# A change to a kernel

A Trainium2 kernel in raw Bass. Each change is traced through the code before it is run; then its result is given, and at the end why.

## The inputs

From the reference program:

~~~python
D_MODEL = 1024
BATCH = 1
SEQ = 512
DEPTH = 1
HEAD_DIM = 64
N_ATTN_HEADS = 8
ATTN_WIDTH = N_ATTN_HEADS * HEAD_DIM
N_RWKV_HEADS = 8
RWKV_WIDTH = N_RWKV_HEADS * HEAD_DIM
MIX_WIDTH = ATTN_WIDTH + RWKV_WIDTH
RWKV_DECAY_LORA = 32
RWKV_AAA_LORA = 32
RWKV_GATE_LORA = 96
RWKV_SHIFT_WIDTH = 3 * RWKV_WIDTH + RWKV_DECAY_LORA + RWKV_AAA_LORA + RWKV_GATE_LORA
IN_PROJ_WIDTH = 3 * ATTN_WIDTH + RWKV_SHIFT_WIDTH
RWKV_DECAY_SCALE = math.exp(-0.5)
RWKV_GN_EPS = HEAD_DIM * 1e-5
MOBA_BLOCK = 256
MOBA_TOPK = 3
MOBA_QCHUNK = 32
N_EXPERTS = 32
TOP_K = 4
D_EXPERT = D_MODEL
SWIGLU_LIMIT = 7.0
SWIGLU_ALPHA = 1.702
MOE_BLOCK = 256
NORM_EPS = 1e-6
NEG_INF = -1e30
kernel_name = "hymba_moba_rwkv7_gptoss_moe_block"
_drawn_inputs = setup_inputs
def setup_inputs(seed: int = 0) -> dict:
    key = jax.random.key(seed)
    ks = jax.random.split(key, 32)
    L, D, E, F = DEPTH, D_MODEL, N_EXPERTS, D_EXPERT
    nrm = lambda k, shape, s: jax.random.normal(k, shape, jnp.float32) * s
    return {
        "x": nrm(ks[0], (BATCH, SEQ, D), 1.0),
        "norm_mix_g": 1.0 + nrm(ks[1], (L, D), 0.05),
        "w_in": nrm(ks[2], (L, D, IN_PROJ_WIDTH), D ** -0.5),
        "attn_norm_g": 1.0 + nrm(ks[3], (L, ATTN_WIDTH), 0.05),
        "rwkv_mu": jax.random.uniform(ks[4], (L, RWKV_SHIFT_WIDTH), jnp.float32),
        "rwkv_w0": nrm(ks[5], (L, RWKV_WIDTH), 0.5),
        "rwkv_w2": nrm(ks[6], (L, RWKV_DECAY_LORA, RWKV_WIDTH), 0.1),
        "rwkv_a0": nrm(ks[7], (L, RWKV_WIDTH), 0.1),
        "rwkv_a2": nrm(ks[8], (L, RWKV_AAA_LORA, RWKV_WIDTH), 0.1),
        "rwkv_g2": nrm(ks[9], (L, RWKV_GATE_LORA, RWKV_WIDTH), RWKV_GATE_LORA ** -0.5),
        "rwkv_k_k": 0.85 + nrm(ks[10], (L, RWKV_WIDTH), 0.05),
        "rwkv_k_a": 1.0 + nrm(ks[11], (L, RWKV_WIDTH), 0.05),
        "rwkv_r_k": nrm(ks[12], (L, N_RWKV_HEADS, HEAD_DIM), 0.1),
        "rwkv_ln_g": 1.0 + nrm(ks[13], (L, RWKV_WIDTH), 0.05),
        "rwkv_ln_b": nrm(ks[14], (L, RWKV_WIDTH), 0.01),
        "w_out": nrm(ks[15], (L, MIX_WIDTH, D), MIX_WIDTH ** -0.5),
        "norm_ffn_g": 1.0 + nrm(ks[16], (L, D), 0.05),
        "w_router": nrm(ks[17], (L, D, E), D ** -0.5),
        "b_router": nrm(ks[18], (L, E), 0.01),
        "moe_w_gate": nrm(ks[19], (L, E, D, F), D ** -0.5),
        "moe_b_gate": nrm(ks[20], (L, E, F), 0.01),
        "moe_w_up": nrm(ks[21], (L, E, D, F), D ** -0.5),
        "moe_b_up": nrm(ks[22], (L, E, F), 0.01),
        "moe_w_down": nrm(ks[23], (L, E, F, D), F ** -0.5),
        "moe_b_down": nrm(ks[24], (L, E, D), 0.01),
        "norm_final_g": 1.0 + nrm(ks[25], (D,), 0.05),
    }
def setup_inputs(seed=0):
    import zlib
    import numpy as np
    out = dict(_drawn_inputs(seed))
    spreads = {}
    factors = {'rwkv_k_k': 15.085,
     'rwkv_ln_b': 5.495,
     'b_router': 2.725,
     'moe_b_gate': 8.0,
     'moe_b_up': 22.06,
     'moe_b_down': 8.0}
    for name, (base, spread) in spreads.items():
        noise = np.random.default_rng([zlib.crc32(name.encode()), seed]).standard_normal(out[name].shape)
        drawn = base * np.exp(spread * noise) if base else spread * noise
        out[name] = __import__('jax').numpy.asarray(drawn.astype(out[name].dtype))
    for name, factor in factors.items():
        out[name] = (out[name] * factor).astype(out[name].dtype)
    return out
~~~

## The kernel

This version passes the check below. Parts that the changes do not touch are left out, as marked.

~~~python
import math
from contextlib import ExitStack
import concourse.bass as bass
from concourse import mybir
def hymba_block(nc, t_in, out):
    F32, F32R, BF16 = mybir.dt.float32, mybir.dt.float32r, mybir.dt.bfloat16
    I32, U32 = mybir.dt.int32, mybir.dt.uint32
    ALU = mybir.AluOpType
    ACT = mybir.ActivationFunctionType
    AXX = mybir.AxisListType.X
    ds = bass.ds
    P = 128
    D, SEQ, HD = 1024, 512, 64
    TT = SEQ // P
    KT = D // P
    HP = 4
    CH = 64
    NE, TOPK = 32, 4
    NB = SEQ * TOPK // P + NE
    C = 1024
    NRAW, NHL = 6, 4
    IN_CH, OUT_CH = 26, 8
    MOE0 = IN_CH + OUT_CH
    PER = 24
    DECAY = math.exp(-0.5)
    EPS, GN_EPS = 1e-6, HD * 1e-5
    LIMIT, ALPHA = 7.0, 1.702
    SKIP = 1.0e6
    NBT = NB + 2
    MU, W0, A0, KK_, KA_, RK_, LNG, LNB, ATG = 0, 14, 18, 22, 26, 30, 34, 38, 42
    NPAR = 17
    x_d = t_in["x"][0]
    w_in_v = t_in["w_in"][0].rearrange("(p k) n -> p k n", k=KT)
    w_out_v = t_in["w_out"][0].rearrange("(c p) n -> p c n", p=P)
    wg_v = t_in["moe_w_gate"].rearrange("l e (p k) f -> (l e) p (k f)", k=KT)
# ... lines 36 to 38 left out
    def sb(name, shape, dt=F32, scope=None):
        return (scope or ctx).enter_context(nc.sbuf_tensor(name, shape, dt))
    def sem(name):
        return ctx.enter_context(nc.semaphore(name))
    with ctx:
        pair = [ctx.enter_context(nc.psum_tensor(f"banks{2 * i}_{2 * i + 1}", [P, 1024], F32)) for i in range(4)]
        bank = [pair[i // 2][:, (i % 2) * 512:(i % 2) * 512 + 512] for i in range(8)]
        H = sb("residual", [P, TT, D])
        raw = sb("w_raw", [P, NRAW, C])
        whi = sb("w_hi", [P, NHL, C], F32R)
        wlo = sb("w_lo", [P, NHL, C], F32R)
        biasb = sb("expert_bias_parts", [96, 3, D], BF16)
        ident = sb("ident", [P, P])
        ss = sb("sum_squares", [P, 3 * TT])
# ... lines 53 to 68 left out
        idx_y = sb("slot_pair", [P, NBT], I32)
        gates = sb("gates", [P, TT, TOPK])
        pre = ExitStack()
        par_rows = sb("param_rows", [48, P], scope=pre)
        par = sb("params", [P, 48], scope=pre)
        one_m_ka = sb("one_minus_k_a", [P, HP], scope=pre)
        g_mix = sb("norm_mix_g", [P, KT], scope=pre)
# ... lines 76 to 83 left out
        SCM = sb("scan_mult", [P, 8 * 65], scope=pre)
        RX = sb("r_shifted", [P, HP, 512], scope=pre)
        KX = sb("k_shifted", [P, HP, 512], scope=pre)
        VX = sb("v_shifted", [P, HP, 512], scope=pre)
        XL = sb("lora_shifted", [P, 2, 512], scope=pre)
        xs = sb("x_scaled", [P, 2, D], scope=pre)
        MA = xs[:, :, :].rearrange("p a (b t) -> p (a b) t", b=2)
        q_scope = ExitStack()
        QT = sb("qT", [P, HP, 512], scope=q_scope)
        KTT = sb("kT", [P, HP, 512], scope=q_scope)
        VA = sb("v_att", [P, TT, 512], scope=q_scope)
# ... lines 95 to 97 left out
        XR = sb("x_unshifted", [P, 2, 513], scope=a_scope)
        DF = sb("x_shift_diff", [P, 2, 512], scope=a_scope)
# ... lines 100 to 102 left out
        SC = sb("scores", [P, 2, 512], scope=q_scope)
        PR = sb("probs", [P, 2, 512], scope=q_scope)
        PRT = sb("probs_T", [P, 2, 512], scope=q_scope)
# ... lines 106 to 108 left out
        ON = sb("att_norm", [P, 8, HD], scope=q_scope)
        OSQ = sb("att_sq", [P, 8, HD], scope=q_scope)
# ... lines 111 to 114 left out
        KKN = sb("minus_kk", [P, HP, 512], scope=r_scope)
        BV = sb("b_vec", [P, HP, 512], scope=r_scope)
        CS = sb("decay_cumsum", [P, HP, 8, CH + 1], scope=r_scope)
        p_scope = ExitStack()
        SIG = sb("decay_sigmoid", [P, HP, 8, CH + 1], scope=p_scope)
        TL = sb("tanh_lora", [32, 512], scope=p_scope)
        AV = sb("a_vec", [P, HP, 512], scope=p_scope)
# ... lines 122 to 128 left out
        EI = sb("exp_neg_cs", [P, HP, 2, CH], scope=l_scope)
# ... lines 130 to 134 left out
        BP = sb("bonus_product", [P, HP, P], scope=l_scope)
# ... lines 136 to 138 left out
        AZ = sb("a_z0_rows", [P, 8, 2, CH], scope=l_scope)
# ... lines 140 to 142 left out
        UZ = sb("u_z_rows", [P, 2, 8, CH], scope=l_scope)
        R2 = sb("r2_T", [P, HP, P], scope=l_scope)
        SN = sb("state_sum", [P, HP, P], scope=l_scope)
        ST = sb("state_T", [P, HP, P], scope=l_scope)
# ... lines 147 to 151 left out
        G = sb("gate_T", [P, HP, 512], scope=o_scope)
# ... lines 153 to 164 left out
        LG = sb("logits", [P, TT, NE], scope=rt)
# ... lines 166 to 168 left out
        OH = sb("onehot", [P, TT, TOPK, NE], scope=rt)
        MB = sb("member", [P, TT, NE], BF16, scope=rt)
# ... lines 171 to 189 left out
        skipv = sb("slot_skip", [P, NBT], scope=rt)
        rt.close()
        mo = ctx.enter_context(ExitStack())
        XB = sb("x_block", [P, 2, D], scope=mo)
        xbh = [sb(f"x_block_T_hi{q}", [P, KT, P], F32R, scope=mo) for q in range(2)]
        xbl = [sb(f"x_block_T_lo{q}", [P, KT, P], F32R, scope=mo) for q in range(2)]
        now_x = [sb(f"gather_rows{q}", [P, 1], I32, scope=mo) for q in range(2)]
        now_y = sb("scatter_rows", [P, 1], I32, scope=mo)
        bsel = sb("bias_selector", [96, P], BF16, scope=mo)
        GT = sb("gate_act", [P, D], scope=mo)
        SG = sb("gate_sigmoid", [P, D], scope=mo)
        UP = sb("up_act", [P, D], scope=mo)
        HB = sb("h_block", [P, D], scope=mo)
        hbh = sb("h_block_T_hi", [P, KT, P], F32R, scope=mo)
        hbl = sb("h_block_T_lo", [P, KT, P], F32R, scope=mo)
        YB = sb("y_block", [P, D], scope=mo)
        YG = sb("y_pairs", [P, 2, TOPK, D], scope=mo)
        g_fin = sb("norm_final_g", [P, D], scope=mo)
        FO = sb("final_out", [P, 2, D], scope=mo)
        xn2_d = nc.dram_tensor("xn2_rows", (SEQ, D), F32, kind="Internal").ap()
        y_d = nc.dram_tensor("y_pair_rows", (SEQ * TOPK, D), F32, kind="Internal").ap()
        sems = {}
        def S(name):
            if name not in sems:
                sems[name] = ctx.enter_context(nc.semaphore(name))
            return sems[name]
        class Chain:
            def __init__(self, eng, name):
                self.eng, self.sem, self.base, self.n = eng, S(name), 0, 0
            def link(self, ins):
                self.n += 1
                ins.then_inc(self.sem, 1)
                self.eng.wait_ge(self.sem, self.base + self.n)
        raw_in = [S(f"raw_chunk_in_{i}") for i in range(NRAW)]
        hi_done, lo_done, w_used = S("hi_done"), S("lo_done"), S("weights_used")
        def load_chunk(sp, n, k, src, view=None):
            if not (isinstance(n, int) and n < NRAW):
                sp.wait_ge(lo_done, n - (NRAW - 1))
            dst = raw[:, k % NRAW, :] if view is None else view(raw[:, k % NRAW, :])
            sp.dma_start(dst, src).then_inc(raw_in[k % NRAW], 16)
        def make_hi(act, n, k, turn, width=C):
            act.wait_ge(raw_in[k % NRAW], 16 * (turn + 1))
            if not (isinstance(n, int) and n < NHL):
                act.wait_ge(w_used, n - (NHL - 1))
            act.activation(whi[:, k % NHL, 0:width], raw[:, k % NRAW, 0:width], ACT.Copy).then_inc(hi_done, 1)
        def make_lo(dve, n, k, width=C):
            dve.wait_ge(hi_done, n + 1)
            dve.tensor_tensor(wlo[:, k % NHL, 0:width], raw[:, k % NRAW, 0:width],
                              whi[:, k % NHL, 0:width].bitcast(F32), ALU.subtract).then_inc(lo_done, 1)
        def in_width(n):
            return C if n < 24 else 4 * 160
        def hi_range(act, a, b):
            for n in range(a, b):
                make_hi(act, n, n, n // NRAW, in_width(n) if n < IN_CH else C)
        def lo_range(dve, a, b):
            for n in range(a, b):
                make_lo(dve, n, n, in_width(n) if n < IN_CH else C)
        def three(pe, o, wh, wl, xh, xl, start, stop, w_moving):
            for t, (w, x) in enumerate(((wh, xh), (wh, xl), (wl, xh))):
                lhs, rhs = (x, w) if w_moving else (w, x)
                last = pe.matmul(o, lhs, rhs, start=start and t == 0, stop=stop and t == 2)
            return last
        def bc(ap, shape, axis):
            return ap.unsqueeze(axis).to_broadcast(shape)
        eye4 = bc(ident[:, :], [P, HP, P], 1)
        def tiles(ap, tt):
            return ap[:, :, ds(tt * P, P)]
        def tile_chunks(ap, tt):
            return ap.rearrange("p h (c t) -> p h c t", t=CH)[:, :, ds(tt * 2, 2), :]
        block = ctx.enter_context(nc.Block())
        @block.sync
        def _(sp):
            for tt in range(TT):
                sp.dma_start(H[:, tt, :], x_d[tt * P:(tt + 1) * P, :]).then_inc(S("x_in"), 16)
            for n in range(IN_CH):
                if n < 24:
                    g, q = n // 4, n % 4
                    load_chunk(sp, n, n, w_in_v[:, 2 * q:2 * q + 2, 512 * g:512 * g + 512],
                               lambda r: r.rearrange("p (k n) -> p k n", k=2))
                else:
                    q = n - 24
                    load_chunk(sp, n, n, w_in_v[:, 4 * q:4 * q + 4, 3072:3232],
                               lambda r: r[:, 0:640].rearrange("p (k n) -> p k n", k=4))
            for c in range(OUT_CH):
                load_chunk(sp, IN_CH + c, IN_CH + c, w_out_v[:, c, :])
            sp.wait_ge(S("state_written"), 2 * TT + 1)
            sp.wait_ge(S("rwkv_out"), TT)
            for tt in range(TT):
                sp.dma_start(H[:, tt, :], x_d[tt * P:(tt + 1) * P, :]).then_inc(S("x_again"), 16)
            sp.wait_ge(S("mix_added"), 8)
            sp.dma_start(g_ffn[:, :], t_in["norm_ffn_g"][0].partition_broadcast(P)).then_inc(S("g_ffn_in"), 16)
            for tt in range(TT):
                sp.wait_ge(S("xn2_ok"), tt + 1)
                sp.dma_start(xn2_d[tt * P:(tt + 1) * P, :], XN2[:, tt, :]).then_inc(S("xn2_stored"), 16)
            def chunk_src(w, e, c):
                return w[ds(e, 1), :, c * C:(c + 1) * C].rearrange("o p n -> (o p) n")
            sp.wait_ge(S("tables_ok"), 1)
            nb = sp.value_load(n_blk[0:1, 0:1], min_val=16, max_val=NB - 1)
            sp.wait_ge(S("xn2_stored"), 16 * TT)
            sp.dma_start(g_fin[:, :], t_in["norm_final_g"].partition_broadcast(P)).then_inc(S("g_fin_in"), 16)
            e0 = sp.value_load(blk_exp[0:1, 0:1], min_val=0, max_val=NE - 1)
            for c in range(8):
                load_chunk(sp, MOE0 + c, MOE0 + c, chunk_src(wg_v, e0, c))
            def block_loads(i):
                e = sp.value_load(blk_exp[0:1, ds(i, 1)], min_val=0, max_val=NE - 1)
                en = sp.value_load(blk_exp[0:1, ds(i + 1, 1)], min_val=0, max_val=NE - 1)
                base = MOE0 + 8 + i * PER
                for k, (w, ex) in enumerate(((wu_v, e), (wg_v, en), (wd_v, e))):
                    for c in range(8):
                        load_chunk(sp, base + (8 * k + c), MOE0 + 8 + 8 * k + c, chunk_src(w, ex, c))
            block_loads(0)
            block_loads(1)
            with sp.Fori(0, (NB - 2) // 2) as it:
# ... lines 303 to 313 left out
            for tt in range(TT):
                sp.wait_ge(S("final_ok"), tt + 1)
                sp.dma_start(out[0, tt * P:(tt + 1) * P, :], FO[:, tt % 2, :]).then_inc(S("out_stored"), 16)
                if tt < TT - 2:
                    sp.wait_ge(S("out_stored"), 16 * (tt + 1))
# ... lines 319 to 322 left out
        def _(pool):
            ch = Chain(pool, "pool_chain")
            pool.memset(par_rows[:, :], 0.0).then_inc(S("param_rows_zero"), 1)
            pool.memset(XR[:, :, 0:1], 0.0).then_inc(S("zero_columns"), 1)
            def keep(buf, view, pattern, base, cm, op, fill=0.0):
                ch.link(pool.affine_select(out=view, in_=view, compare_op=op, fill=fill, base=base,
                                           pattern=pattern, channel_multiplier=cm))
# ... lines 330 to 410 left out
            RKP = par[:, RK_:RK_ + HP]
# ... lines 412 to 437 left out
            def gather(j, q, links):
                ic.base, ic.n = links, 0
                ic.link(pool.tensor_copy(now_x[q][:, :], idx_x[:, ds(j, 1)]))
                pool.sem_inc(S("index_ready"), 1)
                pool.indirect_dma_start(
                    out=XB[:, q, :], out_offset=None, in_=xn2_d,
                    in_offset=bass.IndirectOffsetOnAxis(ap=now_x[q][:, :].bitcast(U32), axis=0),
                    bounds_check=last_x, oob_is_err=False).then_inc(S(f"xb_in{q}"), 16)
            def scatter(j, links):
                if not (isinstance(j, int) and j == 0):
                    pool.wait_ge(S("y_stored"), j * 16)
                ic.base, ic.n = links, 0
                ic.link(pool.tensor_copy(now_y[:, :], idx_y[:, ds(j, 1)]))
                pool.sem_inc(S("index_ready"), 1)
                pool.indirect_dma_start(
                    out=y_d, out_offset=bass.IndirectOffsetOnAxis(ap=now_y[:, :].bitcast(U32), axis=0),
                    in_=YB[:, :], in_offset=None,
                    bounds_check=last_y, oob_is_err=False).then_inc(S("y_stored"), 16)
            def select(j):
                pool.tensor_copy(bsel[:, :], expsel[:, ds(j, 1)].to_broadcast([96, P])).then_inc(S("bias_sel"), 1)
# ... lines 458 to 460 left out
            def block_pool(i, q, prev):
                pool.wait_ge(S("up_down_bias"), i + 1)
                pool.wait_ge(S("xT_ps"), i + 1)
                select(i + 1)
                gather(i + 2, q, 2 if prev is None else i * 2 + 1)
                if prev is not None:
                    pool.wait_ge(S("y_act"), i)
                    pool.wait_ge(S("y_dve"), i)
                    scatter(prev, i * 2 + 2)
# ... lines 470 to 486 left out
        def xT_hi(act, j, q):
            act.wait_ge(S("xT_ps"), j + 1)
            for b in range(2):
                ins = act.activation(xbh[q][:, 4 * b:4 * b + 4, :].rearrange("p k t -> p (k t)"), bank[6 + b], ACT.Copy)
            ins.then_inc(S("xT_hi"), 1)
        def y_act(act, i, prev):
            act.wait_ge(w_used, i * PER + (MOE0 + 8))
            if not (isinstance(prev, int) and prev == 0):
                act.wait_ge(S("y_stored"), prev * 16)
            act.activation(YB[:, 0:512], bank[4], ACT.Copy).then_inc(S("y_act"), 1)
        def block_act(act, i, q, prev):
            base = MOE0 + 8 + i * PER
            def hi(k):
                make_hi(act, base + k, MOE0 + 8 + k, i * (PER // NRAW) + (MOE0 + 8 + k) // NRAW)
            for k in range(2):
                hi(k)
            act.wait_ge(S("gate_ok"), i + 1)
            act.activation(SG[:, :], GT[:, :], ACT.Sigmoid, scale=ALPHA).then_inc(S("sigmoid_ok"), 1)
            for k in range(2, 4):
                hi(k)
            if prev is not None:
                y_act(act, i, prev)
            for k in range(4, 8):
                hi(k)
            xT_hi(act, i + 1, 1 - q)
            for k in range(8, 17):
                hi(k)
            act.wait_ge(S("hT_ps"), i + 1)
            for b in range(2):
                ins = act.activation(hbh[:, 4 * b:4 * b + 4, :].rearrange("p k t -> p (k t)"), bank[6 + b], ACT.Copy)
            ins.then_inc(S("hT_hi"), 1)
            for k in range(17, 24):
                hi(k)
        @block.scalar
        def _(act):
# ... lines 522 to 537 left out
            act.dma_start(par_rows[RK_:RK_ + 4, :], t_in["rwkv_r_k"][0].rearrange("(r a) c -> r (a c)", a=2))\
                .then_inc(S("params_in"), 16)
            act.wait_ge(S("x_in"), 64)
            for tt in range(TT):
                ins = act.activation(pair[tt][:, :], H[:, tt, :], ACT.Square, accum_out=ss[:, tt:tt + 1])
# ... lines 543 to 546 left out
            for k in range(KT):
                act.activation(xnh[:, k, :], bank[k], ACT.Copy, scale=g_mix[:, k:k + 1]).then_inc(S("xnh_ok"), 1)
            for g in range(7):
                b0 = (g % 2) * 4
                hi_range(act, 4 * g + 4, min(4 * g + 8, IN_CH + NHL))
                act.wait_ge(w_used, min(4 * g + 4, IN_CH))
                if g == 0:
                    for c in range(4):
                        ins = act.activation(QT[:, c, :], bank[b0 + c], ACT.Copy, scale=HD ** -0.5)
                    ins.then_inc(S("group0_out"), 1)
                elif g == 2:
                    for c in range(4):
                        ins = act.activation(VA[:, c, :], bank[b0 + c], ACT.Copy)
                    ins.then_inc(S("group2_out"), 1)
                elif g >= 3:
                    for c in range(4 if g < 6 else 2):
                        i = 4 * (g - 3) + c
# ... lines 564 to 569 left out
            for u in range(33):
# ... lines 571 to 577 left out
                if u >= 1:
# ... lines 579 to 581 left out
                    if v >= 2:
                        act.wait_ge(S("att_pv"), v - 1)
                    act.activation(PRT[:, v % 2, 0:nk], bank[2 + v % 2][:, 0:nk], ACT.Copy).then_inc(S("probsT_ok"), 1)
            act.wait_ge(S("att_done"), 1)
            act.activation(TL[:, :], XL[0:32, 0, :], ACT.Tanh)
# ... lines 587 to 599 left out
            with act.Fori(0, TT) as tt:
# ... lines 601 to 603 left out
                act.activation(EI[:, :, :, :], cs[:, :, :, 1:CH + 1], ACT.Exp, scale=DECAY).then_inc(S("exp_ok"), 1)
                act.activation(VSt[:, :, :], tiles(VX[:, :, :], tt), ACT.Copy).then_inc(S("v_tile"), 1)
                act.wait_ge(S("rows_ps"), tt + 1)
                act.activation(Bt[:, :], bank[1], ACT.Copy)
# ... lines 608 to 625 left out
            for h in range(HP):
                act.wait_ge(S("gate_ps"), h + 1)
                act.activation(G[:, h, :], bank[h], ACT.Copy).then_inc(S("gate_out"), 1)
            for c in range(4):
                act.activation(mxh[:, c, :], MA[:, c, :], ACT.Copy).then_inc(S("mix_hi_ok"), 1)
            for h in range(HP + 1):
                if h < HP:
# ... lines 633 to 636 left out
                if h >= 1:
                    act.wait_ge(S("gn_normed"), h)
                    act.activation(mxh[:, 3 + h, :], U1[:, (h - 1) % 2, :], ACT.Copy).then_inc(S("mix_hi_ok"), 1)
                if h < HP:
                    act.wait_ge(S("gn_var"), h + 1)
# ... lines 642 to 648 left out
            for k in range(0, KT, 2):
                act.activation(X2T[:, k, :], bank[k], ACT.Copy).then_inc(S("x2T_act"), 1)
            act.wait_ge(S("top_ok"), 1)
            for tt in range(TT):
# ... lines 653 to 658 left out
            for c in range(8):
                if c == 4:
                    xT_hi(act, 0, 0)
                make_hi(act, MOE0 + c, MOE0 + c, (MOE0 + c) // NRAW)
            block_act(act, 0, 0, None)
            block_act(act, 1, 1, 0)
            with act.Fori(0, (NB - 2) // 2) as it:
# ... lines 666 to 674 left out
        def xT_lo(dve, j, q):
            dve.wait_ge(S("xT_hi"), j + 1)
            for b in range(2):
                ins = dve.tensor_tensor(xbl[q][:, 4 * b:4 * b + 4, :].rearrange("p k t -> p (k t)"), bank[6 + b],
                                        xbh[q][:, 4 * b:4 * b + 4, :].rearrange("p k t -> p (k t)").bitcast(F32),
                                        ALU.subtract)
            ins.then_inc(S("xT_ok"), 1)
        def gate_part(dve, j):
            if isinstance(j, int) and j == 0:
                dve.wait_ge(w_used, MOE0 + 8)
            else:
                dve.wait_ge(w_used, j * PER + MOE0)
                dve.wait_ge(S("h_ok"), j)
            dve.tensor_scalar(GT[:, :], pair[0][:, :], LIMIT, None, ALU.min).then_inc(S("gate_ok"), 1)
        def y_dve(dve, i, prev):
            dve.wait_ge(w_used, i * PER + (MOE0 + 8))
            if not (isinstance(prev, int) and prev == 0):
                dve.wait_ge(S("y_stored"), prev * 16)
            dve.tensor_copy(YB[:, 512:1024], bank[5]).then_inc(S("y_dve"), 1)
        def block_dve(dve, i, q, prev):
            base = MOE0 + 8 + i * PER
            def lo(k):
                make_lo(dve, base + k, MOE0 + 8 + k)
            for k in range(3):
                lo(k)
            dve.wait_ge(S("sigmoid_ok"), i + 1)
            dve.tensor_tensor(GT[:, :], GT[:, :], SG[:, :], ALU.mult).then_inc(S("glu_ok"), 1)
            lo(3)
            if prev is not None:
                y_dve(dve, i, prev)
            for k in range(4, 8):
                lo(k)
            xT_lo(dve, i + 1, 1 - q)
            for k in range(8, 12):
                lo(k)
            dve.wait_ge(w_used, base + 8)
            dve.tensor_scalar(UP[:, :], pair[1][:, :], LIMIT, -LIMIT, ALU.min, ALU.max).then_inc(S("up_ok"), 1)
            dve.wait_ge(S("up_ok"), i + 1)
            dve.wait_ge(S("glu_ok"), i + 1)
            dve.scalar_tensor_tensor(HB[:, :], UP[:, :], 1.0, GT[:, :], ALU.add, ALU.mult).then_inc(S("h_ok"), 1)
            for k in range(12, 17):
                lo(k)
            dve.wait_ge(S("hT_hi"), i + 1)
            for b in range(2):
                ins = dve.tensor_tensor(hbl[:, 4 * b:4 * b + 4, :].rearrange("p k t -> p (k t)"), bank[6 + b],
                                        hbh[:, 4 * b:4 * b + 4, :].rearrange("p k t -> p (k t)").bitcast(F32),
                                        ALU.subtract)
            ins.then_inc(S("hT_ok"), 1)
            for k in range(17, 20):
                lo(k)
            gate_part(dve, i + 1)
            for k in range(20, 24):
                lo(k)
        @block.vector
        def _(dve):
# ... lines 730 to 737 left out
            for tt in range(TT):
                if tt >= 2:
                    dve.wait_ge(S("xT_first"), tt - 1)
                dve.tensor_scalar(xs[:, tt % 2, :], H[:, tt, :], rms[:, tt:tt + 1], None, ALU.mult).then_inc(S("xs_ok"), 1)
            for k in range(KT):
                dve.wait_ge(S("xnh_ok"), k + 1)
                dve.scalar_tensor_tensor(xnl[:, k, :], bank[k], g_mix[:, k:k + 1], xnh[:, k, :].bitcast(F32),
                                         ALU.mult, ALU.subtract).then_inc(S("xnl_ok"), 1)
            dsts = [RX, KX, VX]
            for g in range(7):
# ... lines 748 to 776 left out
            def gain(qt):
                dve.wait_ge(S("attT_ps"), qt + 1)
                return dve.tensor_tensor(MA[:, :, qt * P:(qt + 1) * P], bank[6 + qt % 2].rearrange("p (c t) -> p c t", t=P),
                                         bc(par[:, ATG:ATG + 4], [P, 4, P], 2), ALU.mult)
# ... lines 781 to 797 left out
            def inverse_root(y, x, tmp):
                ch.link(dve.reciprocal(y, y))
                ch.link(dve.tensor_tensor(tmp, y, y, ALU.mult))
                ch.link(dve.scalar_tensor_tensor(tmp, tmp, -0.5, x, ALU.mult, ALU.mult))
                ch.link(dve.scalar_tensor_tensor(y, tmp, 1.5, y, ALU.add, ALU.mult))
# ... lines 803 to 823 left out
            def m4(m):
                return bc(m, [P, HP, P], 1)
            def bk(b):
                return bank[b].rearrange("p (h t) -> p h t", t=P)
            lc = Chain(dve, "dve_tile_chain")
            DVE_LINKS = 4
# ... lines 830 to 894 left out
            def mix_low(h):
                dve.wait_ge(S("mix_hi_ok"), 4 + h + 1)
                dve.tensor_tensor(mxl[:, 4 + h, :], U1[:, h % 2, :], mxh[:, 4 + h, :].bitcast(F32), ALU.subtract)\
                    .then_inc(S("mix_ok"), 1)
# ... lines 899 to 914 left out
                dve.tensor_tensor(U1[:, h % 2, :], U1[:, h % 2, :], G[:, h, :], ALU.mult).then_inc(S("gn_normed"), 1)
            mix_low(HP - 1)
            lo_range(dve, IN_CH + NHL, MOE0)
            dve.wait_ge(S("x_again"), 64)
            dve.wait_ge(w_used, MOE0)
            for tt in range(TT):
                for f in range(2):
# ... lines 922 to 967 left out
            NP = TT * TOPK
# ... lines 969 to 997 left out
            for c in range(8):
                if c == 4:
                    xT_lo(dve, 0, 0)
                make_lo(dve, MOE0 + c, MOE0 + c)
            gate_part(dve, 0)
            block_dve(dve, 0, 0, None)
            block_dve(dve, 1, 1, 0)
# ... lines 1005 to 1028 left out
        def att_flip(pe, qt):
            pe.wait_ge(S("att_on"), qt + 1)
            if qt >= 2:
                pe.wait_ge(S("att_gained"), qt - 1)
            on = ON[:, :, :].rearrange("p h d -> p (h d)")
            for c in range(4):
                last = pe.matmul(bank[6 + qt % 2][:, c * P:(c + 1) * P], on[:, c * P:(c + 1) * P], ident[:, :],
                                 start=True, stop=True, is_transpose=True)
            last.then_inc(S("attT_ps"), 1)
        @block.tensor
        def _(pe):
            def flip(o, i, n=P):
                return pe.matmul(o, i, ident[0:n, 0:n], start=True, stop=True, is_transpose=True)
# ... lines 1042 to 1051 left out
            pe.wait_ge(S("xnl_ok"), KT)
            for g in range(6):
                b0 = (g % 2) * 4
                if g in (2, 3, 4):
                    pe.wait_ge(S(f"group{g - 2}_out"), 1)
                if g == 5:
                    pe.wait_ge(S("unshifted_ok"), 4)
                for q in range(4):
                    n = 4 * g + q
                    pe.wait_ge(lo_done, n + 1)
                    wh = whi[:, n % NHL, :].rearrange("p (k n) -> p k n", k=2)
                    wl = wlo[:, n % NHL, :].rearrange("p (k n) -> p k n", k=2)
                    for c in range(4):
                        for j in range(2):
# ... lines 1066 to 1071 left out
                            else:
                                last = three(pe, bank[b0 + c], wh[:, j, cs], wl[:, j, cs], xnh[:, k, :], xnl[:, k, :],
                                             start, stop, False)
                    last.then_inc(w_used, 1)
            pe.wait_ge(S("unshifted_ok"), 8)
            for q in range(2):
                n = 24 + q
                pe.wait_ge(lo_done, n + 1)
                wh = whi[:, n % NHL, 0:640].rearrange("p (k n) -> p k n", k=4)
                wl = wlo[:, n % NHL, 0:640].rearrange("p (k n) -> p k n", k=4)
                for o, cs in ((bank[0], slice(0, P)), (bank[1][0:96, :], slice(64, 160))):
                    for j in range(4):
                        k = 4 * q + j
                        last = three(pe, o, wh[:, j, cs], wl[:, j, cs], xnh[:, k, :], xnl[:, k, :], k == 0, k == KT - 1,
                                     False)
                last.then_inc(w_used, 1)
            pe.wait_ge(S("unshifted_ok"), 14)
            pe.wait_ge(S("group1_out"), 1)
            pe.wait_ge(S("group2_out"), 1)
            for u in range(34):
                if u < 32:
                    qt, h = u // 8, u % 8
# ... lines 1094 to 1139 left out
                def products(banks, left, right):
                    for h in range(HP):
                        for j in range(2):
                            r = slice(64 * j, 64 * j + 64)
                            last = pe.matmul(bank[banks + j][:, h * P:(h + 1) * P], left[r, h, :], right[r, h, :],
                                             start=True, stop=True)
                    return last
# ... lines 1147 to 1246 left out
            for c in range(OUT_CH):
                n = IN_CH + c
                pe.wait_ge(lo_done, n + 1)
                pe.wait_ge(S("mix_ok"), c + 1)
                for tt in range(TT):
                    for f in range(2):
                        ts, fs = slice(tt * P, (tt + 1) * P), slice(512 * f, 512 * f + 512)
                        last = three(pe, bank[2 * tt + f], whi[:, n % NHL, fs], wlo[:, n % NHL, fs], mxh[:, c, ts],
                                     mxl[:, c, ts], c == 0, c == OUT_CH - 1, True)
                last.then_inc(w_used, 1)
            pe.wait_ge(S("mix_added"), 8)
            for tt in range(TT):
# ... lines 1259 to 1278 left out
            NP = TT * TOPK
# ... lines 1280 to 1287 left out
            def bias(o, w, f, last_of=False):
                return pe.matmul(o, bsel[:, :], biasb[:, w, 512 * f:512 * f + 512], start=True, stop=False)
            def chunk(n, k, o, xh, xl, kt):
                pe.wait_ge(lo_done, n + 1)
                for f in range(2):
                    fs = slice(512 * f, 512 * f + 512)
                    last = three(pe, o[:, fs], whi[:, k % NHL, fs], wlo[:, k % NHL, fs], xh[:, kt, :], xl[:, kt, :],
                                 False, kt == KT - 1, True)
                last.then_inc(w_used, 1)
            def block_transpose(src, done):
                for k in range(KT):
                    last = flip(bank[6 + k // 4][:, (k % 4) * P:(k % 4 + 1) * P], src[:, k::KT])
                last.then_inc(done, 1)
# ... lines 1301 to 1305 left out
            for c in range(8):
                if c == 0:
                    pe.wait_ge(S("xT_ok"), 1)
                chunk(MOE0 + c, MOE0 + c, pair[0], xbh[0], xbl[0], c)
            def xb_turn(j, q):
                return (j // 2 + 1) if isinstance(j, int) else (j + (1 if q else 2)) // 2
            def block_pe(i, q, prev):
                base, k0 = MOE0 + 8 + i * PER, MOE0 + 8
                if prev is not None:
                    pe.wait_ge(S("up_ok"), i)
                for f in range(2):
                    bias(bank[2 + f], 1, f)
                if prev is not None:
                    pe.wait_ge(S("y_act"), i)
                    pe.wait_ge(S("y_dve"), i)
                for f in range(2):
                    last = bias(bank[4 + f], 2, f)
                last.then_inc(S("up_down_bias"), 1)
                for c in range(8):
                    chunk(base + c, k0 + c, pair[1], xbh[q], xbl[q], c)
                    if c == 3:
                        pe.wait_ge(S(f"xb_in{1 - q}"), xb_turn(i + 1, 1 - q) * 16)
                        if prev is not None:
                            pe.wait_ge(S("hT_ok"), i)
                        block_transpose(XB[:, 1 - q, :], S("xT_ps"))
                pe.wait_ge(S("gate_ok"), i + 1)
                pe.wait_ge(S("bias_sel"), i + 2)
                for f in range(2):
                    bias(bank[f], 0, f)
                pe.wait_ge(S("xT_ok"), i + 2)
                for c in range(8):
                    chunk(base + (8 + c), k0 + 8 + c, pair[0], xbh[1 - q], xbl[1 - q], c)
                    if c == 4:
                        pe.wait_ge(S("h_ok"), i + 1)
                        block_transpose(HB[:, :], S("hT_ps"))
                pe.wait_ge(S("hT_ok"), i + 1)
                for c in range(8):
                    chunk(base + (16 + c), k0 + 16 + c, pair[2], hbh, hbl, c)
# ... lines 1344 to 1350 left out
_INS = ["x", "norm_mix_g", "w_in", "attn_norm_g", "rwkv_mu", "rwkv_w0", "rwkv_w2", "rwkv_a0", "rwkv_a2", "rwkv_g2",
        "rwkv_k_k", "rwkv_k_a", "rwkv_r_k", "rwkv_ln_g", "rwkv_ln_b", "w_out", "norm_ffn_g", "w_router", "b_router",
        "moe_w_gate", "moe_b_gate", "moe_w_up", "moe_b_up", "moe_w_down", "moe_b_down", "norm_final_g"]
def kernel(**inputs):
# ... lines 1355 to 1360 left out
    for name in _INS:
        a = _np.ascontiguousarray(inputs[name])
        arrays[f"in_{name}_dram"] = a
        aps[name] = nc.dram_tensor(f"in_{name}_dram", a.shape, _mybir.dt.from_np(a.dtype), kind="ExternalInput").ap()
    out = nc.dram_tensor("out_0_dram", (1, 512, 1024), _mybir.dt.float32, kind="ExternalOutput").ap()
# ... lines 1366 to 1369 left out
~~~

## The check

Each version is built for the chip and then run in the instruction-level simulator with its race detector on. The run must end, and the outputs must be finite and agree with the reference within bounds. A version can fail by a data race, a semaphore race, a deadlock, NaN or inf, wrong values, a read of memory that it has not written, or a refusal by the build. The simulator fills memory that was never written with NaN and refuses most reads of bytes that still belong to an earlier tile.

## Change 1, to the kernel above

~~~diff
--- before.py
+++ after.py
@@ -19,6 +19,7 @@
     NB = SEQ * TOPK // P + NE
     C = 1024
     NRAW, NHL = 6, 4
+    NRAW2, NHL2 = 12, 8
     IN_CH, OUT_CH = 26, 8
     MOE0 = IN_CH + OUT_CH
     PER = 24
@@ -44,9 +45,6 @@
         pair = [ctx.enter_context(nc.psum_tensor(f"banks{2 * i}_{2 * i + 1}", [P, 1024], F32)) for i in range(4)]
         bank = [pair[i // 2][:, (i % 2) * 512:(i % 2) * 512 + 512] for i in range(8)]
         H = sb("residual", [P, TT, D])
-        raw = sb("w_raw", [P, NRAW, C])
-        whi = sb("w_hi", [P, NHL, C], F32R)
-        wlo = sb("w_lo", [P, NHL, C], F32R)
         biasb = sb("expert_bias_parts", [96, 3, D], BF16)
         ident = sb("ident", [P, P])
         ss = sb("sum_squares", [P, 3 * TT])
@@ -69,6 +67,9 @@
         idx_y = sb("slot_pair", [P, NBT], I32)
         gates = sb("gates", [P, TT, TOPK])
         pre = ExitStack()
+        raw = sb("w_raw", [P, NRAW, C], scope=pre)
+        whi = sb("w_hi", [P, NHL, C], F32R, scope=pre)
+        wlo = sb("w_lo", [P, NHL, C], F32R, scope=pre)
         par_rows = sb("param_rows", [48, P], scope=pre)
         par = sb("params", [P, 48], scope=pre)
         one_m_ka = sb("one_minus_k_a", [P, HP], scope=pre)
@@ -190,6 +191,9 @@
         skipv = sb("slot_skip", [P, NBT], scope=rt)
         rt.close()
         mo = ctx.enter_context(ExitStack())
+        raw2 = sb("expert_w_raw", [P, NRAW2, C], scope=mo)
+        whi2 = sb("expert_w_hi", [P, NHL2, C], F32R, scope=mo)
+        wlo2 = sb("expert_w_lo", [P, NHL2, C], F32R, scope=mo)
         XB = sb("x_block", [P, 2, D], scope=mo)
         xbh = [sb(f"x_block_T_hi{q}", [P, KT, P], F32R, scope=mo) for q in range(2)]
         xbl = [sb(f"x_block_T_lo{q}", [P, KT, P], F32R, scope=mo) for q in range(2)]
@@ -203,9 +207,9 @@
         hbh = sb("h_block_T_hi", [P, KT, P], F32R, scope=mo)
         hbl = sb("h_block_T_lo", [P, KT, P], F32R, scope=mo)
         YB = sb("y_block", [P, D], scope=mo)
-        YG = sb("y_pairs", [P, 2, TOPK, D], scope=mo)
+        YG = raw2[:, 0:2 * TOPK, :].rearrange("p (a k) d -> p a k d", a=2)
         g_fin = sb("norm_final_g", [P, D], scope=mo)
-        FO = sb("final_out", [P, 2, D], scope=mo)
+        FO = XB
         xn2_d = nc.dram_tensor("xn2_rows", (SEQ, D), F32, kind="Internal").ap()
         y_d = nc.dram_tensor("y_pair_rows", (SEQ * TOPK, D), F32, kind="Internal").ap()
         sems = {}
@@ -220,30 +224,39 @@
                 self.n += 1
                 ins.then_inc(self.sem, 1)
                 self.eng.wait_ge(self.sem, self.base + self.n)
-        raw_in = [S(f"raw_chunk_in_{i}") for i in range(NRAW)]
         hi_done, lo_done, w_used = S("hi_done"), S("lo_done"), S("weights_used")
-        def load_chunk(sp, n, k, src, view=None):
-            if not (isinstance(n, int) and n < NRAW):
-                sp.wait_ge(lo_done, n - (NRAW - 1))
-            dst = raw[:, k % NRAW, :] if view is None else view(raw[:, k % NRAW, :])
-            sp.dma_start(dst, src).then_inc(raw_in[k % NRAW], 16)
-        def make_hi(act, n, k, turn, width=C):
-            act.wait_ge(raw_in[k % NRAW], 16 * (turn + 1))
-            if not (isinstance(n, int) and n < NHL):
-                act.wait_ge(w_used, n - (NHL - 1))
-            act.activation(whi[:, k % NHL, 0:width], raw[:, k % NRAW, 0:width], ACT.Copy).then_inc(hi_done, 1)
-        def make_lo(dve, n, k, width=C):
-            dve.wait_ge(hi_done, n + 1)
-            dve.tensor_tensor(wlo[:, k % NHL, 0:width], raw[:, k % NRAW, 0:width],
-                              whi[:, k % NHL, 0:width].bitcast(F32), ALU.subtract).then_inc(lo_done, 1)
+        class Ring:
+            def __init__(self, raw_, hi_, lo_, nraw, nhl, start, before):
+                self.raw, self.hi, self.lo, self.nraw, self.nhl = raw_, hi_, lo_, nraw, nhl
+                self.landed = [S(f"weights_in_{i}") for i in range(nraw)]
+                self.start = start
+                self.before = before
+            def load(self, sp, n, k, src, view=None):
+                if not isinstance(n, int) or n >= self.start + self.nraw:
+                    sp.wait_ge(lo_done, n - (self.nraw - 1))
+                dst = self.raw[:, k % self.nraw, :]
+                sp.dma_start(dst if view is None else view(dst), src).then_inc(self.landed[k % self.nraw], 16)
+            def make_hi(self, act, n, k, turn, width=C):
+                act.wait_ge(self.landed[k % self.nraw], 16 * (turn + 1 + self.before[k % self.nraw]))
+                if not isinstance(n, int) or n >= self.start + self.nhl:
+                    act.wait_ge(w_used, n - (self.nhl - 1))
+                act.activation(self.hi[:, k % self.nhl, 0:width], self.raw[:, k % self.nraw, 0:width], ACT.Copy)\
+                    .then_inc(hi_done, 1)
+            def make_lo(self, dve, n, k, width=C):
+                dve.wait_ge(hi_done, n + 1)
+                dve.tensor_tensor(self.lo[:, k % self.nhl, 0:width], self.raw[:, k % self.nraw, 0:width],
+                                  self.hi[:, k % self.nhl, 0:width].bitcast(F32), ALU.subtract).then_inc(lo_done, 1)
+        ring = Ring(raw, whi, wlo, NRAW, NHL, 0, [0] * NRAW)
+        xring = Ring(raw2, whi2, wlo2, NRAW2, NHL2, MOE0,
+                     [len(range(i, MOE0, NRAW)) if i < NRAW else 0 for i in range(NRAW2)])
         def in_width(n):
             return C if n < 24 else 4 * 160
         def hi_range(act, a, b):
             for n in range(a, b):
-                make_hi(act, n, n, n // NRAW, in_width(n) if n < IN_CH else C)
+                ring.make_hi(act, n, n, n // NRAW, in_width(n) if n < IN_CH else C)
         def lo_range(dve, a, b):
             for n in range(a, b):
-                make_lo(dve, n, n, in_width(n) if n < IN_CH else C)
+                ring.make_lo(dve, n, n, in_width(n) if n < IN_CH else C)
         def three(pe, o, wh, wl, xh, xl, start, stop, w_moving):
             for t, (w, x) in enumerate(((wh, xh), (wh, xl), (wl, xh))):
                 lhs, rhs = (x, w) if w_moving else (w, x)
@@ -264,18 +277,18 @@
             for n in range(IN_CH):
                 if n < 24:
                     g, q = n // 4, n % 4
-                    load_chunk(sp, n, n, w_in_v[:, 2 * q:2 * q + 2, 512 * g:512 * g + 512],
+                    ring.load(sp, n, n, w_in_v[:, 2 * q:2 * q + 2, 512 * g:512 * g + 512],
                                lambda r: r.rearrange("p (k n) -> p k n", k=2))
                 else:
                     q = n - 24
-                    load_chunk(sp, n, n, w_in_v[:, 4 * q:4 * q + 4, 3072:3232],
+                    ring.load(sp, n, n, w_in_v[:, 4 * q:4 * q + 4, 3072:3232],
                                lambda r: r[:, 0:640].rearrange("p (k n) -> p k n", k=4))
             for c in range(OUT_CH):
-                load_chunk(sp, IN_CH + c, IN_CH + c, w_out_v[:, c, :])
+                ring.load(sp, IN_CH + c, IN_CH + c, w_out_v[:, c, :])
             sp.wait_ge(S("state_written"), 2 * TT + 1)
             sp.wait_ge(S("rwkv_out"), TT)
             for tt in range(TT):
-                sp.dma_start(H[:, tt, :], x_d[tt * P:(tt + 1) * P, :]).then_inc(S("x_again"), 16)
+                sp.dma_start(H[:, tt, :], x_d[tt * P:(tt + 1) * P, :]).then_inc(S("x_in"), 16)
             sp.wait_ge(S("mix_added"), 8)
             sp.dma_start(g_ffn[:, :], t_in["norm_ffn_g"][0].partition_broadcast(P)).then_inc(S("g_ffn_in"), 16)
             for tt in range(TT):
@@ -289,14 +302,14 @@
             sp.dma_start(g_fin[:, :], t_in["norm_final_g"].partition_broadcast(P)).then_inc(S("g_fin_in"), 16)
             e0 = sp.value_load(blk_exp[0:1, 0:1], min_val=0, max_val=NE - 1)
             for c in range(8):
-                load_chunk(sp, MOE0 + c, MOE0 + c, chunk_src(wg_v, e0, c))
+                xring.load(sp, MOE0 + c, c, chunk_src(wg_v, e0, c))
             def block_loads(i):
                 e = sp.value_load(blk_exp[0:1, ds(i, 1)], min_val=0, max_val=NE - 1)
                 en = sp.value_load(blk_exp[0:1, ds(i + 1, 1)], min_val=0, max_val=NE - 1)
                 base = MOE0 + 8 + i * PER
                 for k, (w, ex) in enumerate(((wu_v, e), (wg_v, en), (wd_v, e))):
                     for c in range(8):
-                        load_chunk(sp, base + (8 * k + c), MOE0 + 8 + 8 * k + c, chunk_src(w, ex, c))
+                        xring.load(sp, base + (8 * k + c), 8 + 8 * k + c, chunk_src(w, ex, c))
             block_loads(0)
             block_loads(1)
             with sp.Fori(0, (NB - 2) // 2) as it:
@@ -497,7 +510,7 @@
         def block_act(act, i, q, prev):
             base = MOE0 + 8 + i * PER
             def hi(k):
-                make_hi(act, base + k, MOE0 + 8 + k, i * (PER // NRAW) + (MOE0 + 8 + k) // NRAW)
+                xring.make_hi(act, base + k, 8 + k, i * (PER // NRAW2) + (8 + k) // NRAW2)
             for k in range(2):
                 hi(k)
             act.wait_ge(S("gate_ok"), i + 1)
@@ -553,11 +566,11 @@
                 if g == 0:
                     for c in range(4):
                         ins = act.activation(QT[:, c, :], bank[b0 + c], ACT.Copy, scale=HD ** -0.5)
-                    ins.then_inc(S("group0_out"), 1)
+                    ins.then_inc(S("qv_out"), 1)
                 elif g == 2:
                     for c in range(4):
                         ins = act.activation(VA[:, c, :], bank[b0 + c], ACT.Copy)
-                    ins.then_inc(S("group2_out"), 1)
+                    ins.then_inc(S("qv_out"), 1)
                 elif g >= 3:
                     for c in range(4 if g < 6 else 2):
                         i = 4 * (g - 3) + c
@@ -659,7 +672,7 @@
             for c in range(8):
                 if c == 4:
                     xT_hi(act, 0, 0)
-                make_hi(act, MOE0 + c, MOE0 + c, (MOE0 + c) // NRAW)
+                xring.make_hi(act, MOE0 + c, c, c // NRAW2)
             block_act(act, 0, 0, None)
             block_act(act, 1, 1, 0)
             with act.Fori(0, (NB - 2) // 2) as it:
@@ -694,7 +707,7 @@
         def block_dve(dve, i, q, prev):
             base = MOE0 + 8 + i * PER
             def lo(k):
-                make_lo(dve, base + k, MOE0 + 8 + k)
+                xring.make_lo(dve, base + k, 8 + k)
             for k in range(3):
                 lo(k)
             dve.wait_ge(S("sigmoid_ok"), i + 1)
@@ -915,7 +928,7 @@
                 dve.tensor_tensor(U1[:, h % 2, :], U1[:, h % 2, :], G[:, h, :], ALU.mult).then_inc(S("gn_normed"), 1)
             mix_low(HP - 1)
             lo_range(dve, IN_CH + NHL, MOE0)
-            dve.wait_ge(S("x_again"), 64)
+            dve.wait_ge(S("x_in"), 128)
             dve.wait_ge(w_used, MOE0)
             for tt in range(TT):
                 for f in range(2):
@@ -998,7 +1011,7 @@
             for c in range(8):
                 if c == 4:
                     xT_lo(dve, 0, 0)
-                make_lo(dve, MOE0 + c, MOE0 + c)
+                xring.make_lo(dve, MOE0 + c, c)
             gate_part(dve, 0)
             block_dve(dve, 0, 0, None)
             block_dve(dve, 1, 1, 0)
@@ -1052,8 +1065,10 @@
             pe.wait_ge(S("xnl_ok"), KT)
             for g in range(6):
                 b0 = (g % 2) * 4
-                if g in (2, 3, 4):
-                    pe.wait_ge(S(f"group{g - 2}_out"), 1)
+                if g in (2, 4):
+                    pe.wait_ge(S("qv_out"), g // 2)
+                if g == 3:
+                    pe.wait_ge(S("group1_out"), 1)
                 if g == 5:
                     pe.wait_ge(S("unshifted_ok"), 4)
                 for q in range(4):
@@ -1087,7 +1102,7 @@
                 last.then_inc(w_used, 1)
             pe.wait_ge(S("unshifted_ok"), 14)
             pe.wait_ge(S("group1_out"), 1)
-            pe.wait_ge(S("group2_out"), 1)
+            pe.wait_ge(S("qv_out"), 2)
             for u in range(34):
                 if u < 32:
                     qt, h = u // 8, u % 8
@@ -1291,7 +1306,7 @@
                 pe.wait_ge(lo_done, n + 1)
                 for f in range(2):
                     fs = slice(512 * f, 512 * f + 512)
-                    last = three(pe, o[:, fs], whi[:, k % NHL, fs], wlo[:, k % NHL, fs], xh[:, kt, :], xl[:, kt, :],
+                    last = three(pe, o[:, fs], whi2[:, k % NHL2, fs], wlo2[:, k % NHL2, fs], xh[:, kt, :], xl[:, kt, :],
                                  False, kt == KT - 1, True)
                 last.then_inc(w_used, 1)
             def block_transpose(src, done):
@@ -1306,11 +1321,11 @@
             for c in range(8):
                 if c == 0:
                     pe.wait_ge(S("xT_ok"), 1)
-                chunk(MOE0 + c, MOE0 + c, pair[0], xbh[0], xbl[0], c)
+                chunk(MOE0 + c, c, pair[0], xbh[0], xbl[0], c)
             def xb_turn(j, q):
                 return (j // 2 + 1) if isinstance(j, int) else (j + (1 if q else 2)) // 2
             def block_pe(i, q, prev):
-                base, k0 = MOE0 + 8 + i * PER, MOE0 + 8
+                base, k0 = MOE0 + 8 + i * PER, 8
                 if prev is not None:
                     pe.wait_ge(S("up_ok"), i)
                 for f in range(2):
~~~

### Trace

1. Hunks in order.
 - `NRAW2, NHL2 = 12, 8` are new.
 - `raw`, `whi`, `wlo` (24 + 16 + 16 KiB) move from the outer scope to the head of `pre`.
 - `raw2`, `whi2`, `wlo2` (48 + 32 + 32 KiB) open `mo`.
 - `YG` becomes a view of slots 0 to 7 of `raw2`, and `FO` becomes `XB`.
 - `class Ring` replaces the three chunk helpers, with semaphores `weights_in_0..11`, of which 0..5 are shared by both rings.
 - Loads, `make_hi` and `make_lo` go through `ring` or `xring`. Expert `k` now starts at 0.
 - `x_again` folds into `x_in` (target 128). `group0_out` and `group2_out` fold into `qv_out`.
 - PE `chunk` reads `whi2`/`wlo2` with `k0 = 8`.

2. Space. New `mo` holds 112 + `XB` 8 + `xbh` 8 + `xbl` 8 + four activation buffers 16 + `hbh`/`hbl` 8 + `YB` 4 + `g_fin` 4, about 168 KiB. `H` adds 16 and `biasb` 6, so about 190 KiB against roughly 208 KiB usable. Unprinted persistent tensors prevent an exact total. The printed ones among them (`ident`, `ss`, `idx_y`, `gates`) are under 1 KiB each. Nothing printed exceeds the limit.

3. Do the shared landing semaphores carry the right base? Dense chunks number 34. `len(range(i, 34, 6))` gives 6, 6, 6, 6, 5, 5 for i = 0 to 5, and slots 6 to 11 give 0. Expert chunk 0 waits `16*(0+1+6)` = 112 on slot 0, after 96 from the dense ring. Chunk 4 waits 96 after 80. Chunk 6 waits 16. These match.

4. Turns inside the expert loop. Block 0, k=0 has local chunk 8: slot 8, turn 0, target 16. At k=4, chunk 12: slot 0, turn 1, target 128. Block 20, k=0 gives turn 40, and true chunk 488 divided by 12 is 40. Block 47, k=23 is chunk 1159: slot 7, turn 96, while the formula gives 94 + 31//12 = 96. Since 24 is a multiple of both 12 and 8, static slot numbers agree with the runtime chunk.

5. Reuse distance. `load` at n=46 waits `lo_done` 35, so chunk 34 has been split before slot 0 is refilled. `make_lo` itself follows `hi_done`, so both readers are past. `make_hi` at n=42 waits `w_used` 35, so PE has released hi slot 0, and `make_lo` inherits that through `hi_done`. First-lap skips use `start + nraw` = 46 and `start + nhl` = 42, correct for empty rings. PE's `k % NHL2` with k0=8 starts at slot 0 for chunk 42, matching the producers.

6. Could a deeper ring deadlock ACT, DVE and PE? Loads only run further ahead: the `lo_done` distance grows from 5 to 11 and the `w_used` distance from 3 to 7. ACT and DVE program order is unchanged. No new cycle appears.

7. Does `x_in` admit a wrong increment? The second four DMAs follow `state_written` and `rwkv_out`. ACT's 64 wait is at its start, and those late stages descend from it. The 128 target needs all eight transfers in full. The Trainium skill warns that a partial count across DMAs in flight says little; here only whole groups are awaited.

8. `qv_out`: ACT increments once at g=0 and once at g=2. PE waits 1 before g=2, and 2 before g=4 and attention. The second increment follows `w_used` 12, produced after PE's wait for 1. `group1_out` is still awaited at g=3. Ordered.

9. Dense ring in `pre`: the last hi/lo reads are the out-projection, and DVE waits `w_used` MOE0 before adding. The printed `g_ffn` DMA waits `mix_added`. Other early `rt` writers are left out, so no finding.

10. `raw2` over `rt`: twelve first loads carry no `lo_done` wait. They follow `tables_ok` and `xn2_stored` 64 on SP. Stored `XN2` rows and table inputs are thereby finished. Whether ACT's gate work after `top_ok` is also behind `tables_ok` lies in omitted lines, so this stays an open exposure, not a finding.

11. `YG` over slots 0 to 7: pair gathers depend on the final stored `y`. A final `y` needs every down-projection chunk to have been split and used, so raw readers precede it. The prefetched gate chunks are consumed by the same block's `pair[0]` matmuls, so no weight load is left in flight. This alias closes on the printed dependencies, given the final gathers follow `y_stored`.

12. `FO = XB`: does every write to `XB` finish before the final DVE writes? `block_pool` calls `gather(i + 2, q, ...)` and increments `xb_in{q}`. PE waits `xb_turn(i + 1, 1 - q)`, which covers only the other half. For i=0, gather 2 fills half 0 and is awaited in block 1. For the final block, say i=47, gather 49 fills half 1 and its consumer would be block 48, which does not exist. `NBT = NB + 2` = 50 leaves an index column for precisely that trailing gather.

13. Can a later DMA close it? `scatter` is issued afterwards from the same queue and raises `y_stored`. The Trainium skill says queue order does not order completion; the DMA's own semaphore shows that its data landed. Neither the scatters nor the `YG` gathers raise that trailing `xb_in`. `index_ready` marks the index copy, not the transfer.

14. Could it write no bytes? Unused slots may hold `SKIP`, which `bounds_check` suppresses. That would leave an empty transfer, but the destination named by the instruction is still half of `XB`, and the index values are built in omitted lines. The old separate `FO` had no such overlap. The final SP wait protects reuse between output tiles only, not this first write.

15. Forecast: counters, slots and shapes hold. The leading fault is the trailing gather into half of `XB`, with no printed completion wait before DVE writes `FO` there. An unseen drain, or an empty-footprint treatment, would make it pass. The `raw2` overlay of `rt` is the second exposure, of the same kind.

Verdict before the run: it fails with a data race (chance of passing: 46 in 100).

### Result

The version passed the check.

## Why change 1 passed

A near version failed with a data race:

~~~text
RaceCondition: Single-core race (core 0)
WRITE(expert_w_raw) without proper synchronization with prior op READ(expert_w_raw) which is DVE instruction #565, but this WRITE is only synchronized with DVE instructions through #562. The current op is SDMA packets on HWDGE queue of SP (qSPDynamicHW) engines 0,1,2,3,4,5,6,7,8,9,10,11,12,13,14,15 (#80 on engine 0).
Prior Instruction I-3274 : DVE TensorTensor wait:S[hi_done]>=55 out=[dt.float32r@expert_w_lo_set+4096:[[8192, 128], [1, 1024]]] in=[dt.float32@expert_w_raw_set+8192:[[12288, 128], [1, 1024]], dt.float32@expert_w_hi_set+4096:[[8192, 128], [1, 1024]]] op=AluOpType.subtract  update:S[lo_done]++1
[cut]
~~~

From that version to this one:

~~~diff
--- before.py
+++ after.py
@@ -227,10 +227,11 @@
         hi_done, lo_done, w_used = S("hi_done"), S("lo_done"), S("weights_used")
         class Ring:
-            def __init__(self, raw_, hi_, lo_, nraw, nhl, before):
+            def __init__(self, raw_, hi_, lo_, nraw, nhl, start, before):
                 self.raw, self.hi, self.lo, self.nraw, self.nhl = raw_, hi_, lo_, nraw, nhl
                 self.landed = [S(f"weights_in_{i}") for i in range(nraw)]
+                self.start = start
                 self.before = before
             def load(self, sp, n, k, src, view=None):
-                if k >= self.nraw or not isinstance(n, int):
+                if not isinstance(n, int) or n >= self.start + self.nraw:
                     sp.wait_ge(lo_done, n - (self.nraw - 1))
                 dst = self.raw[:, k % self.nraw, :]
@@ -238,5 +239,5 @@
             def make_hi(self, act, n, k, turn, width=C):
                 act.wait_ge(self.landed[k % self.nraw], 16 * (turn + 1 + self.before[k % self.nraw]))
-                if k >= self.nhl or not isinstance(n, int):
+                if not isinstance(n, int) or n >= self.start + self.nhl:
                     act.wait_ge(w_used, n - (self.nhl - 1))
                 act.activation(self.hi[:, k % self.nhl, 0:width], self.raw[:, k % self.nraw, 0:width], ACT.Copy)\
@@ -246,6 +247,7 @@
                 dve.tensor_tensor(self.lo[:, k % self.nhl, 0:width], self.raw[:, k % self.nraw, 0:width],
                                   self.hi[:, k % self.nhl, 0:width].bitcast(F32), ALU.subtract).then_inc(lo_done, 1)
-        ring = Ring(raw, whi, wlo, NRAW, NHL, [0] * NRAW)
-        xring = Ring(raw2, whi2, wlo2, NRAW2, NHL2, [len(range(i, MOE0, NRAW)) if i < NRAW else 0 for i in range(NRAW2)])
+        ring = Ring(raw, whi, wlo, NRAW, NHL, 0, [0] * NRAW)
+        xring = Ring(raw2, whi2, wlo2, NRAW2, NHL2, MOE0,
+                     [len(range(i, MOE0, NRAW)) if i < NRAW else 0 for i in range(NRAW2)])
         def in_width(n):
             return C if n < 24 else 4 * 160
~~~

The easiest place to break is the second trip over a static `k`. In `block_loads(1)` the first up chunk has n = 34+8+24 = 66 but again `k` = 8. `Ring.load` tests `n >= self.start + self.nraw`, 66 >= 46, so SP waits `lo_done` 55 before refilling slot 8.

The near version tested `k >= self.nraw`. With 8 < 12 and `n` an integer, chunks 66 to 69 skipped the wait. The message fits exactly: the prior read waits `hi_done` 55, so n = 54, local chunk 20. That is raw slot 8 (offset 8192) and lo slot 4 (offset 4096), and it is the 55th `lo_done`. The last wait SP did make, for n = 65, was 54, raised by `lo(11)`. The `up_ok` and `h_ok` instructions stand between `lo(11)` and `lo(12)`, which gives #562 against #565.

The deciding rule comes from the code and the message: a slot is refilled only after the reader of its previous chunk, `n - nraw`, has counted. `make_hi` was never exposed, since block `k` starts at 8 = `NHL2`; its edit is equivalent. The pass says nothing about the chip.

The trace in hindsight. Steps 12 to 15 went wrong as a finding. "The final block, say i=47" and "no printed completion wait" turned the absence of a visible wait into the leading fault. The tail of the Pool program is left out, so the printed lines could not carry that verdict. The trace also never asked how 47 fits `max_val=NB-1`, which bounds `nb` at 47 blocks, so the last index would be 46 if the loop is guarded by `nb`; that guard is not printed. The passing run reports no race on `XB`, nor on the `rt` overlay of step 10; which lines order them is not shown.

Step 5 held the deciding line and approved it from "first-lap skips" alone. It never ran `block_loads(1)`, where `k` returns to 8 while n is 66, the one trip that separates `n` from `k`. The printed calls sufficed. The other counts recompute correctly: the 112 and 96 targets, turns 40 and 96, the 168 KiB sum.

To carry over. When a ring's first-lap exemption is rewritten and its slot argument restarts in each unrolled block, run the second block's loads and check that the exemption is decided by the global chunk number, not by the repeating slot argument.
